# A change to a kernel

A Trainium2 kernel in Tile. Each change is traced through the code before it is run; then its result is given, and at the end why.

## The inputs

From the reference program:

~~~python
D_MODEL = 1024
BATCH = 1
SEQ = 1024
DEPTH = 1
DEC_BATCH = 8
DEC_SEQ = 8
PAST_LEN = 256
PAGE_SIZE = 128
GDN_HEADS = 4
GDN_DK = 128
GDN_DV = 128
GDN_QKV = GDN_HEADS * (2 * GDN_DK + GDN_DV)
CONV_W = 4
GDN_CHUNK = 64
NSA_HEADS = 8
NSA_KV_HEADS = 2
NSA_HD = 64
NSA_REP = NSA_HEADS // NSA_KV_HEADS
CMP_LEN = 32
CMP_STRIDE = 16
SEL_BLOCK = 64
N_SEL = 16
WINDOW = 512
Q_BLOCK = 128
SAMPLE_Q_BLOCK = 1
NSA_KV_W = 2 * NSA_KV_HEADS * NSA_HD
MIX_W = GDN_HEADS * GDN_DV + NSA_HEADS * NSA_HD
D_FF = (8 * D_MODEL + 3 * 256 - 1) // (3 * 256) * 256
IN_SIZES = (GDN_QKV, GDN_HEADS, GDN_HEADS, GDN_HEADS * GDN_DV,
            NSA_HEADS * NSA_HD, NSA_KV_W, NSA_KV_W, NSA_KV_W, 3 * NSA_HEADS)
IN_SPLITS = tuple(int(s) for s in np.cumsum(IN_SIZES)[:-1])
N_IN = sum(IN_SIZES)
NEG_INF = -1e30
FORCE_BONUS = 1e4
EPS = 1e-6
kernel_name = "hybrid_gdn_nsa_decode_step"
~~~

The reference program's inputs, by name, type and shape:

~~~text
x_prompt: float32 [1, 1024, 1024]
x_sample: float32 [8, 8, 1024]
cache_cmp_kv: float32 [1, 20, 128, 2, 2, 64]
cache_slc_kv: float32 [1, 20, 128, 2, 2, 64]
page_table: int32 [8, 2]
cache_win_kv: float32 [1, 8, 256, 2, 2, 64]
state_gdn: float32 [1, 8, 4, 128, 128]
state_conv: float32 [1, 8, 3, 1536]
norm_mix: float32 [1, 1024]
w_in: float32 [1, 1024, 3360]
conv_w: float32 [1, 4, 1536]
gdn_a_log: float32 [1, 4]
gdn_dt_bias: float32 [1, 4]
gdn_norm: float32 [1, 128]
nsa_cmp_w: float32 [1, 32, 2, 64, 64]
nsa_cmp_pe: float32 [1, 32, 2, 64]
nsa_norm: float32 [1, 64]
w_out: float32 [1, 1024, 1024]
norm_ffn: float32 [1, 1024]
w_ffn_in: float32 [1, 1024, 5632]
w_ffn_out: float32 [1, 2816, 1024]
norm_final: float32 [1024]
~~~

## The kernel

This version passes the check below. Parts that the changes do not touch are left out, as marked.

~~~python
from contextlib import ExitStack
import concourse.bass as bass
import concourse.tile as tile
from concourse import mybir
from concourse._compat import with_exitstack
from concourse.masks import make_identity
F32 = mybir.dt.float32
F32R = mybir.dt.float32r
I32 = mybir.dt.int32
BF16 = mybir.dt.bfloat16
AF = mybir.ActivationFunctionType
OP = mybir.AluOpType
PSUM = bass.MemoryType.PSUM
DRAM = bass.MemoryType.DRAM
D = 1024
# ... lines 16 to 31 left out
class Piece:
    def __init__(self, name, t0, nt, samples):
# ... lines 34 to 37 left out
        self.sub = self.n // k
        self.subs = [(i * self.sub, self.sub) for i in range(k)]
        self.tiles = [(t, i * 128, 128) for i, t in enumerate(range(t0, t0 + nt))]
        if samples:
            self.tiles.append((8, self.np, NS))
class Filler:
    def __init__(self):
        self.gens, self.left, self.on = [], 0.0, False
    def add(self, gen):
        self.gens.append(gen)
        return gen
    def run(self, us):
        self.left += us
        while self.left > 0 and self.gens:
            self._step()
        self.left = min(self.left, 0.0)
    def drain(self, gen=None):
        while self.gens and (gen is None or gen in self.gens):
            self._step()
    def _step(self):
        self.on = True
        try:
            self.left -= next(self.gens[0])
        except StopIteration:
            self.gens.pop(0)
        self.on = False
class TwoPools:
    EARLY = ("sc", "B", "D", "A", "ia", "ix", "ixT", "itmp", "xz", "egs", "E0", "kn0", "vb0", "am0", "aT0", "qd0")
    def __init__(self, early):
        self.early, self.late = early, None
    def tile(self, shape, dtype, name, tag=None, bufs=1):
        return (self.early if tag in self.EARLY else self.late).tile(shape, dtype, name=name, tag=tag or name, bufs=bufs)
# ... lines 70 to 73 left out
def hybrid_step(ctx, tc, I, O, NA=4):
    nc = tc.nc
    A = Piece("a", 0, NA, False)
    B = Piece("b", NA, 8 - NA, True)
# ... lines 78 to 81 left out
    wpool = ctx.enter_context(tc.tile_pool(name="wpool", bufs=1))
    small = ctx.enter_context(tc.tile_pool(name="small", bufs=1))
    psum = ctx.enter_context(tc.tile_pool(name="psum", bufs=1, space=PSUM))
    ctx.enter_context(nc.allow_low_precision("exact hi/lo parts of float32 operands"))
    ctx.enter_context(nc.allow_non_contiguous_dma("small strided loads"))
    fl = Filler()
    def mm(*a, **k):
        if fl.on:
# ... lines 90 to 94 left out
    fill = fl.run
# ... lines 96 to 109 left out
    def rsqrt(out, ss, scale, eps, n, tag="rs"):
        t = small.tile([128, 16], F32, name="rs_t", tag=tag, bufs=4)
# ... lines 112 to 147 left out
    def x_rows(t, c0=0, c1=D):
        if t < 8:
            return I["x_prompt"][0, t * 128:(t + 1) * 128, c0:c1]
        return I["x_sample"].rearrange("s t c -> (s t) c")[:, c0:c1]
    def sumsq(src, ss, m, width):
        scr = small.tile([128, width], F32, name="sq", tag=f"sq{width}", bufs=1)
        nc.scalar.activation(scr[0:m], src, AF.Square, accum_out=ss)
    def norm(xt, m, gb, out, dump, ss=None):
        if ss is None:
            ss = small.tile([128, 1], F32, name="n_ss", tag="n_ss", bufs=4)
            nc.scalar.activation(dump[0:m], xt[0:m], AF.Square, accum_out=ss[0:m])
        r = small.tile([128, 1], F32, name="n_r", tag="n_r", bufs=4)
# ... lines 160 to 162 left out
    def parts_T(out, m, hi, lo, c0, ps=pd, st=None):
        for q in range(2):
            if ps is pf:
# ... lines 166 to 171 left out
            split(hi[:, 4 * q:4 * q + 4, c0:c0 + m], lo[:, 4 * q:4 * q + 4, c0:c0 + m], v)
        if st is not None and m == NS:
            beside(st, hi[:, :, c0:c0 + m], lo[:, :, c0:c0 + m])
# ... lines 175 to 178 left out
    def make_hT(P, pool, xpool, dpool, tag, bufs):
# ... lines 180 to 183 left out
        for t, c0, m in P.tiles:
            xt = xpool.tile([128, D], F32, name="xt", tag=tag, bufs=bufs)
            nc.sync.dma_start(xt[0:m], x_rows(t))
            dump = dpool.tile([128, D], BF16, name="dump", tag="dump", bufs=1)
            norm(xt, m, gb0[0], xt, dump)
            ready.append((xt, m, hi, lo, c0, pf if P is B else pd, st))
            parts_T(*ready.pop(0))
        return hi, lo, st
    def right(name):
        return tc.alloc_tile_pool(name=name, bufs=1, side="right", reuse_waits="tile")
    hb, ha, hs = right("hb"), right("ha"), right("hs")
    gb0 = []
    x0 = tc.alloc_tile_pool(name="x0", bufs=1, reuse_waits="tile")
    def first_rows():
        hi = ha.tile([128, 8, A.n], F32R, name="hT", tag="hT", bufs=1)
        lo = ha.tile([128, 8, A.n], F32R, name="lT", tag="lT", bufs=1)
        xs = [x0.tile([128, D], F32, name="xt", tag=f"x{i}", bufs=1) for i in range(A.nt)]
        nc.sync.dma_start(xs[0], x_rows(A.t0))
# ... lines 202 to 206 left out
        for i in range(4):
            raws.append(load_raw([(I["w_in"][0, 256 * i:256 * i + 256, C_SLC:C_SLC + 256], 0)], 2, 256, "wt", x0, f"w{i}"))
            if i:
                nc.sync.dma_start(xs[i], x_rows(A.t0 + i))
        gb = small.tile([128, D], F32, name="gb", tag="gb", bufs=1)
        gb0.append(gb)
# ... lines 213 to 217 left out
        def norm_in(i):
            dump = x0.tile([128, D], BF16, name="dump", tag="dump", bufs=1)
            return norm(xs[i], 128, gb, xs[i], dump)
        def cols(i):
            parts_T(xs[i], 128, hi, lo, 128 * i, pm)
        def selection(i):
# ... lines 224 to 230 left out
            o = (A.t0 + i) * 128
# ... lines 232 to 249 left out
    after = tc.issue_after(last.ins if hasattr(last, "ins") else last)
# ... lines 251 to 323 left out
    for i in range(2):
        cw_row = small.tile([4, 768], F32, name="cw_row", tag="xn", bufs=2)
# ... lines 326 to 349 left out
    kvm = tc.alloc_tile_pool(name="kvm", bufs=1)
# ... lines 351 to 361 left out
    gg, dcs, eds, egs, bes = (kvm.tile([128, 9, 4], F32, name=n) for n in ("gg", "dcs", "eds", "egs", "bes"))
# ... lines 363 to 380 left out
    def in_proj(P, hT, pool, pool1):
        hi, lo, st_ = hT
        w_in = I["w_in"][0]
        def feature(c0, evac):
            w = [load_w([(w_in[512 * k:512 * k + 512, c0:c0 + 128], 0)], 4, 128, "wi") for k in range(2)]
            for s0, ns in P.subs:
                acc = pd()
                for k in range(8):
                    wh, wl = w[k // 4]
                    mm3(acc[:, 0:ns], wh[:, k % 4], wl[:, k % 4], hi[:, k, s0:s0 + ns], lo[:, k, s0:s0 + ns],
                        k == 0, k == 7)
                    if k == 7:
                        evac(s0, ns, acc)
                    yield pe_us(3 * ns)
        def token(parts, n, evac):
            w = [load_w([(w_in[256 * k:256 * k + 256, c0:c0 + m], c) for c0, m, c in parts], 2, n, "wt")
                 for k in range(4)]
            for t, c0, m in P.tiles:
                acc = pd()
                for k in range(8):
# ... lines 401 to 403 left out
                    else:
                        rows(acc, n, hi[:, k, c0:c0 + m], lo[:, k, c0:c0 + m], wh[:, k % 2], wl[:, k % 2],
                             k == 0, k == 7)
                    if k == 7:
# ... lines 408 to 412 left out
                        evac(t, c0, m, acc)
                    yield pe_us((2 if m == NS else 3) * n)
        def evac_small(t, c0, m, acc):
# ... lines 416 to 434 left out
        def part1():
            yield from token([(C_WIN, 256, 0), (C_NG, 24, 256), (C_BA, 8, 280)], 288, evac_small)
            nx = 3 + P.np + (11 * NSEQ if P.samples else 0)
            ny = nx - 3
            for f in range(12):
# ... lines 440 to 444 left out
                def evac(s0, ns, acc, xp=xp, xs=xs):
                    npr = min(ns, P.np - s0)
                    nc.scalar.activation(xp[:, 3 + s0:3 + s0 + npr], acc[:, 0:npr], AF.Copy)
# ... lines 448 to 450 left out
                yield from feature(C_QKV + 128 * f, evac)
# ... lines 452 to 460 left out
                th = xp[:, 0:ny]
                nc.scalar.activation(th, y, AF.Tanh)
                nc.vector.scalar_tensor_tensor(y, th, 1.0, y, op0=OP.add, op1=OP.mult)
# ... lines 464 to 469 left out
            for q in range(2):
                def evac(t, c0, m, acc, q=q):
                    th = pool1.tile([128, 256], F32, name="gth", tag="gth", bufs=2)
                    nc.scalar.activation(th[0:m], acc[0:m, 0:256], AF.Tanh, scale=0.5)
                    nc.vector.tensor_scalar(th[0:m], th[0:m], 0.5, 0.5, op0=OP.mult, op1=OP.add)
                    nc.vector.tensor_tensor(th[0:m], acc[0:m, 0:256], th[0:m], op=OP.mult)
                    nc.sync.dma_start(gs_d[row0(t):row0(t) + m, 256 * q:256 * q + 256], th[0:m])
                yield from token([(C_GATE + 256 * q, 256, 0)], 256, evac)
        def part2():
            if P is B:
                yield from token([(C_SLC, 256, 0)], 256, lambda t, c0, m, acc: kv_evac("s", t, m, acc))
            def cmp_evac(t, c0, m, acc):
# ... lines 482 to 486 left out
            yield from token([(C_CMP, 256, 0)], 256, cmp_evac)
            for f in range(4):
                qt = pool.tile([128, P.n], F32, name="qt", tag="y", bufs=2)
                def evac(s0, ns, acc, qt=qt, f=f):
                    nc.scalar.activation(qt[:, s0:s0 + ns], acc[:, 0:ns], AF.Copy, scale=qsc[:, f:f + 1])
                yield from feature(C_NQ + 128 * f, evac)
# ... lines 493 to 509 left out
    def token_scalars(P):
# ... lines 511 to 513 left out
        def tmp(w, name):
            return small.tile([128, 5, w], F32, name=name, tag=name, bufs=1)[:, 0:n]
# ... lines 516 to 539 left out
        nc.vector.tensor_tensor(gg[:, t0:t1], z, bc(nega[:, None, :], [128, n, 4]), op=OP.mult)
        for a, b, m, U, same in ((t0, min(t1, 8), 128, umr, bc(ones, [128, 128])), (8, t1, NS, um_sr, same_s)):
            if a < b:
                w = 4 * (b - a)
                p = pm(name="pdc")
                g = gg[0:m, a:b].rearrange("p t h -> p (t h)")
# ... lines 546 to 551 left out
                dT = small.tile([32, 128], F32, name="dT", tag="sq128", bufs=1)
# ... lines 553 to 573 left out
    def u4(pool, name, bufs=1, p=128, n=512, tag=None):
# ... lines 575 to 578 left out
    def gdn_G(gp, t, m):
# ... lines 580 to 582 left out
        for i in (1, 0, 2):
            x = gp.tile([128, 4, 128], F32, name="sc", tag="sc" if i else "B", bufs=2 if i else 1)
            nc.sync.dma_start(x[:, :, 0:m], sT_d[4 * i:4 * i + 4, :, row0(t):row0(t) + m].rearrange("f p t -> p f t"))
            sc.append(x)
# ... lines 587 to 595 left out
        pwT = u4(gp, "pwT", tag="A")
# ... lines 597 to 601 left out
        ss = small.tile([128, 8], F32, name="ss", tag="ss8", bufs=2)
        kn, vb = (u4(gp, n, tag=f"{n}{par}") for n in ("kn", "vb"))
        for i, (x, dst) in enumerate(((kr, kn), (qT, None), (vr, vb))):
# ... lines 605 to 611 left out
            if dst is not None:
                nc.scalar.activation(dst[0:m], p[0:m], AF.Copy)
        r = small.tile([128, 8], F32, name="r8", tag="r8", bufs=2)
        rsqrt(r[0:m], ss[0:m], 1.0, EPS, 8)
        br = small.tile([128, 8], F32, name="br", tag="br", bufs=2)
# ... lines 617 to 633 left out
        be = small.tile([128, 4], F32, name="be", tag="be", bufs=4)
        nc.vector.tensor_tensor(be[0:m], bes[0:m, t], br[0:m, 4:8], op=OP.mult)
        nc.vector.tensor_tensor(h4(vb, m), h4(vb, m), bc(br[0:m, 0:4, None], [m, 4, 128]), op=OP.mult)
        rq = small.tile([128, 8], F32, name="rq", tag="rq", bufs=4)
# ... lines 638 to 732 left out
    def gdn_out(gp, t, m, po, rq):
        gs = u4(gp, "gs", tag="gs")
        nc.sync.dma_start(gs[0:m], gs_d[row0(t):row0(t) + m])
        ss = small.tile([128, 4], F32, name="oss", tag="oss", bufs=2)
# ... lines 737 to 739 left out
        r = small.tile([128, 4], F32, name="orr", tag="orr", bufs=2)
        rsqrt(r[0:m], ss[0:m], 1.0 / 128, EPS, 4)
        nc.vector.tensor_tensor(r[0:m], r[0:m], rq[0:m, 0:4], op=OP.mult)
        on = u4(gp, "on", tag="nw")
# ... lines 744 to 783 left out
    def gdn_sample(gp, R, xz):
# ... lines 785 to 787 left out
        def state(s):
            x = gp.tile([128, 4, 128], F32, name="Ss", tag=("B", "E0", "E1")[s % 3])
# ... lines 790 to 800 left out
        wq = gp.tile([128, 4, NSEQ, 2, TS], F32, name="wq", tag="A", bufs=1)
# ... lines 802 to 824 left out
        vn = u4(gp, "vn", tag="A")
# ... lines 826 to 851 left out
    def gdn_start(pool, tiles):
        gp = TwoPools(pool)
        t, c0, m = tiles[0]
        R = gdn_G(gp, t, m)
        return gp, (R, gdn_blocks(gp, R))
    def gdn(name, tiles, start):
        nonlocal gz, Zf_s
        gp, before = start
# ... lines 860 to 872 left out
        for t, c0, m in tiles[1:]:
# ... lines 874 to 894 left out
    def compress_prompt(pool, n0, n):
        cwt = load_cmpw(pool, "cmpw")
        s0 = n0 // 8 * 8
        cmpT = pool.tile([128, 2, 8, 2, n0 + n + 1 - s0], F32, name="cmpT", tag="cmpT", bufs=1)
        for t in range(s0 // 8, (n0 + n + 1) // 8):
            st = pool.tile([128, 256], F32, name="cst", tag="cst", bufs=2)
            nc.sync.dma_start(st, kv_rows("c", t).rearrange("t c g d -> t (c g d)"))
            cmp_T(st, cmpT, 8 * t - s0)
# ... lines 903 to 910 left out
        compress(cwt, cmpT, n0 - s0, n, evac)
# ... lines 912 to 962 left out
    def pieces(nt, front):
        k = -(-(front + 128 * nt) // 512)
        out, c = [], 0
        for i in range(k):
            w = 128 * (nt // k + (1 if i >= k - nt % k else 0)) + (front if i == 0 else 0)
            out.append((c, w))
# ... lines 969 to 993 left out
    def attention(tiles, name, after=None):
        ap_ = tc.alloc_tile_pool(name="ap" + name, bufs=1, reuse_waits="tile")
        t_end = tiles[-1][0] + 1
        for g in range(2):
# ... lines 998 to 1007 left out
            for t, c0, m in tiles:
                attend(ap_, g, t, KV)
                if after is not None and (g, t) == EARLY_AT:
                    after()
        ap_.release()
    def attend(ap_, g, t, KV):
# ... lines 1014 to 1023 left out
        sums4 = small.tile([128, 4, 3], F32, name="sums", tag="sums", bufs=2)
        branches = [("s", 0, t + 1, ramp, 896 - 128 * t), ("w", w0 * 128, t + 1 - w0, wramp, 512 - 128 * (t - w0))]
        for hp in range(2):
            pt = {}
            for j in range(2):
# ... lines 1029 to 1031 left out
                mx = small.tile([128, 8], F32, name="mx", tag="mx", bufs=3)
# ... lines 1033 to 1061 left out
                nm = small.tile([128, 3], F32, name="nm", tag="nm", bufs=3)
                co = small.tile([128, 2], F32, name="co", tag="co", bufs=3)
# ... lines 1064 to 1079 left out
            for br, k0, nt, base, b0 in branches:
                for i in range(nt):
                    jobs.append((br, i, 128, KV[br][1][:, k0 // 128 + i].rearrange("p e d -> p (e d)")))
            acc = pacc()
            groups, i = [], 0
            while i < len(jobs):
                k = 2 if jobs[i][0] != "c" else 1
                groups.append(jobs[i:i + k])
# ... lines 1088 to 1095 left out
            for gi, two in enumerate(groups):
# ... lines 1097 to 1111 left out
                ready.append((gi, ph, pl))
# ... lines 1113 to 1128 left out
        f = small.tile([128, 4], F32, name="fsel", tag="fsel", bufs=2)
# ... lines 1130 to 1134 left out
    def nsa_out(pool, t, m, osb, h0, nh):
# ... lines 1136 to 1138 left out
        ss = small.tile([128, 8], F32, name="ss8", tag="ss8n", bufs=2)
        nc.vector.tensor_reduce(ss[0:m, 0:nh], sq[0:m].rearrange("p (h d) -> p h d", h=nh), axis=mybir.AxisListType.X,
                                op=OP.add)
        r = small.tile([128, 8], F32, name="r8n", tag="r8n", bufs=2)
# ... lines 1143 to 1147 left out
    def sample_attention(sp):
# ... lines 1149 to 1210 left out
        for a in range(4):
# ... lines 1212 to 1232 left out
                        nc.tensor.transpose(pk[:, 256 * s + 128 * i:256 * s + 128 * i + 128],
                                            kv[br, s, i][:, 0:128], ident)
                kT = sp.tile([128, 512], F32, name="skT", tag="skT", bufs=SB)
                nc.scalar.activation(kT, pk, AF.Copy)
                fill(0.6)
                p = pm(name="sps")
                for s in range(2):
                    nc.tensor.matmul(p[:, 0:256], qpad[:, 2 * a + s], kT[:, 256 * s:256 * s + 256],
                                     start=s == 0, stop=s == 1)
                for s in range(2):
                    nc.tensor.matmul(p[:, 256:320], qpad[:, 2 * a + s], KnT[br], start=s == 0, stop=s == 1)
                st = sp.tile([128, 384], F32, name="sst" + br, tag="sst" + br, bufs=SB)
                nc.gpsimd.memset(st[:, 320:384], 0.0)
                nc.vector.tensor_tensor_reduce(out=st[:, 0:256], in0=p[:, 0:256], in1=base if br == "s" else wbase,
                                               scale=1.0, scalar=NEG,
                                               op0=OP.add, op1=OP.max, accum_out=mx[:, 2 * bi:2 * bi + 1])
                nc.vector.tensor_tensor_reduce(out=st[:, 256:320], in0=p[:, 256:320],
                                               in1=nbase[:, a].rearrange("p s t -> p (s t)"), scale=1.0,
                                               scalar=mx[:, 2 * bi:2 * bi + 1], op0=OP.add, op1=OP.max,
                                               accum_out=mx[:, 2 * bi + 1:2 * bi + 2])
                sc[br] = (st, mx[:, 2 * bi + 1:2 * bi + 2], bi)
            fill(0.6)
            p = pm(name="sps")
            for s in range(2):
                nc.tensor.matmul(p[:, 0:128], qpad[:, 2 * a + s], ckT_s, start=s == 0, stop=s == 1)
            st = sp.tile([128, 128], F32, name="sstc", tag="sstc", bufs=SB)
            nc.vector.tensor_tensor_reduce(out=st, in0=p[:, 0:128], in1=cbase[:, a].rearrange("p s n -> p (s n)"),
                                           scale=1.0, scalar=NEG, op0=OP.add, op1=OP.max, accum_out=mx[:, 0:1])
            sc["c"] = (st, mx[:, 0:1], 0)
            for br in "csw":
                st, cur, bi = sc[br]
                nc.vector.tensor_tensor(nm[:, bi:bi + 1], cur, nslope, op=OP.mult)
                e = st if br == "c" else st[:, 0:320]
                nc.scalar.activation(e, e, AF.Exp, scale=slope, bias=nm[:, bi:bi + 1], accum_out=sums[:, bi:bi + 1])
            co = sp.tile([128, 3], F32, name="sco", tag="sco", bufs=SB)
            nc.vector.reciprocal(co, sums)
            nc.vector.tensor_tensor(co, co, gcol[:, a], op=OP.mult)
            pT = {}
            for br in "csw":
                st, cur, bi = sc[br]
                nc.vector.tensor_scalar(st, st, co[:, bi:bi + 1], None, op0=OP.mult)
                fill(0.8)
                pp = pm(name="spp")
                if br == "c":
                    nc.tensor.transpose(pp[:, 0:128], st, ident)
                    t_ = sp.tile([128, 128], F32, name="spTc", tag="spTc", bufs=SB)
                    nc.scalar.activation(t_, pp[:, 0:128], AF.Copy)
                else:
                    for i in range(3):
                        nc.tensor.transpose(pp[:, 128 * i:128 * i + 128], st[:, 128 * i:128 * i + 128], ident)
                    t_ = sp.tile([128, 384], F32, name="spT" + br, tag="spT" + br, bufs=SB)
                    nc.scalar.activation(t_[:, 0:256], pp[:, 0:256], AF.Copy)
                    nc.vector.tensor_copy(t_[:, 256:384], pp[:, 256:384])
                pT[br] = t_
            fill(0.8)
            for s in range(2):
                o = oacc[:, (2 * a + s) * 64:(2 * a + s) * 64 + 64]
                mms = [(cv_s, pT["c"][:, 64 * s:64 * s + 64])]
                for br in "sw":
                    for i in range(2):
                        mms.append((kv[br, s, i][:, 128:256], pT[br][:, 128 * i + 64 * s:128 * i + 64 * s + 64]))
                    mms.append((Vn[br][:, 128:256], pT[br][:, 256 + 64 * s:256 + 64 * s + 64]))
                for i, (l, r) in enumerate(mms):
                    nc.tensor.matmul(o, l, r, start=i == 0, stop=i == len(mms) - 1)
        oT = sp.tile([128, 8, NS], F32, name="soT", tag="soT", bufs=1)
        nc.scalar.activation(oT.rearrange("p h (s t) -> p h s t", t=TS),
                             oacc.rearrange("p (s h t) -> p h s t", s=NSEQ, h=8), AF.Copy)
        osb = sp.tile([128, 512], F32, name="sosb", tag="sosb", bufs=1)
        for g in range(2):
            po = pm(name="spo")
            for r in range(4):
                nc.tensor.transpose(po[0:NS, 64 * r:64 * r + 64], oT[64 * g:64 * g + 64, 4 * g + r],
                                    ident[64 * g:64 * g + 64, 64 * g:64 * g + 64])
            nc.scalar.activation(osb[0:NS, 256 * g:256 * g + 256], po[0:NS, 0:256], AF.Copy)
        nsa_out(sp, 8, NS, osb, 0, 8)
    def dense(P, side):
        n = P.n
        psd = pd
        def pool_(nm, sd=side):
            return tc.alloc_tile_pool(name=nm + P.name, bufs=1, side=sd, reuse_waits="tile")
# ... lines 1313 to 1319 stand in the diff
        for t, c0, m in P.tiles:
            for q in range(2):
                mt = (gp_ if P is A else lp_).tile([128, 512], F32, name="mt", tag="gh" if q else "gl", bufs=5 if P is A else 2)
                nc.sync.dma_start(mt[0:m], mix_d[row0(t):row0(t) + m, 512 * q:512 * q + 512])
                gcol = gdn_gcol if q == 0 else nsa_gcol
                pt = (psd if P is A else pf)(name="pt")
                for k in range(4):
                    tp(pt[:, k * m:k * m + m], mt[0:m, 128 * k:128 * k + 128],
                                        ident[0:m, 0:m])
                v = pt[:, 0:4 * m].rearrange("p (k m) -> p k m", k=4)
                h_ = mh[:, 4 * q:4 * q + 4, c0:c0 + m]
                l_ = ml[:, 4 * q:4 * q + 4, c0:c0 + m]
                nc.scalar.activation(h_, v, AF.Copy, scale=gcol)
                nc.vector.scalar_tensor_tensor(l_, v, gcol, h_.bitcast(F32), op0=OP.mult, op1=OP.subtract)
                if m == NS and q == 1:
                    beside(ms, mh[:, :, c0:c0 + m], ml[:, :, c0:c0 + m])
                yield pe_us(8 * m)
        x1 = {}
        def add_rows(t, m, cs, acc):
            n = cs.stop - cs.start
            nc.vector.tensor_tensor(x1[t][0:m, cs], acc[0:m, 0:n], x1[t][0:m, cs], op=OP.add)
            if m == NS:
                nc.vector.tensor_tensor(x1[t][0:m, cs], acc[m:2 * m, 0:n], x1[t][0:m, cs], op=OP.add)
        ss4 = small.tile([128, 5, 4], F32, name="f_ss4", tag="f_ss4", bufs=1)
        def squares(t, m, i, q, cs, dump):
            nc.scalar.activation(dump, x1[t][0:m, cs], AF.Square, accum_out=ss4[0:m, i, q:q + 1])
        def total(m, i, n):
            s1 = small.tile([128, 1], F32, name="f_s", tag="n_ss", bufs=4)
            nc.vector.tensor_reduce(s1[0:m], ss4[0:m, i, 0:n], axis=mybir.AxisListType.X, op=OP.add)
            return s1
        for t, c0, m in P.tiles:
            x1[t] = xp_.tile([128, D], F32, name=f"x1{t}", tag=f"x1{t}", bufs=1)
            nc.sync.dma_start(x1[t][0:m], x_rows(t))
        for q, kh in ((q, kh) for q in range(2) for kh in range(2)):
            cs = slice(512 * q, 512 * q + 512)
            w = [load_w([(I["w_out"][0, 128 * k:128 * k + 128, cs], 0)], 1, 512, "wo") for k in range(4 * kh, 4 * kh + 4)]
            for t, c0, m in P.tiles:
                acc = psd("acc_o")
                for i in range(4):
                    wh, wl = (x[:, 0] for x in w[i])
                    k = 4 * kh + i
                    if m == NS:
                        rows_s(acc, 512, ms[:, k], wh, wl, i == 0, i == 3)
                    else:
                        rows(acc, 512, mh[:, k, c0:c0 + m], ml[:, k, c0:c0 + m], wh, wl, i == 0, i == 3)
# ... lines 1365 to 1372 stand in the diff
        hl = mp_.tile([128, 8, n], F32R, name="hl", tag="ml", bufs=1)
        hs_ = mp_.tile([128, 8, 2 * NS], F32R, name="hs_", tag="ms", bufs=1) if P.samples else None
        def norms(c0_, c1_):
            for t, c0, m in P.tiles:
# ... lines 1377 to 1382 stand in the diff
            y = ys[i // 2][0:m, i % 2] if i < 4 else ys[1][0:m, 2]
            squares(t, m, i, q, cs, y[:, cs])
            if q == 0:
                return
            r = small.tile([128, 1], F32, name="f_r", tag="n_r", bufs=4)
            s1 = total(m, i, 2)
            rsqrt(r[0:m], s1[0:m], 1.0 / D, EPS, 1, "rsd")
            nc.vector.scalar_tensor_tensor(y, x1[t][0:m], r[0:m], gf[0:m], op0=OP.mult, op1=OP.mult)
            dst = O["y_p"][0, t * 128:(t + 1) * 128] if t < 8 else O["y_s"].rearrange("s t c -> (s t) c")
            nc.sync.dma_start(dst, y)
# ... lines 1393 to 1401 stand in the diff
                gs = gp_.tile([128, 2 * NS], F32R, name="gs", tag="gs", bufs=5) if P.samples else None
                wg = [load_w([(w1[512 * k:512 * k + 512, 128 * f:128 * f + 128], 0)], 4, 128, "wg") for k in range(2)]
# ... lines 1404 to 1410 stand in the diff
                        acc = psd("acc_f")
                        for k in range(8):
                            wh, wl = w[k // 4]
                            mm3(acc[:, 0:ns], wh[:, k % 4], wl[:, k % 4], hh[:, k, s0:s0 + ns], hl[:, k, s0:s0 + ns],
                                k == 0, k == 7)
                            if k < 7:
                                yield pe_us(3 * ns)
                        ac.append(acc)
                        if w is wg:
                            yield pe_us(3 * ns)
                    th = gp_.tile([128, P.sub], F32, name="th", tag="th", bufs=2)[:, 0:ns]
                    nc.scalar.activation(th, ac[0][:, 0:ns], AF.Tanh, scale=0.5)
                    nc.vector.scalar_tensor_tensor(th, th, 1.0, ac[0][:, 0:ns], op0=OP.add, op1=OP.mult)
                    nc.vector.scalar_tensor_tensor(th, th, 0.5, ac[1][:, 0:ns], op0=OP.mult, op1=OP.mult)
                    split(gh[:, s0:s0 + ns], gl[:, s0:s0 + ns], th)
                    if P.samples and s0 + ns == n:
                        beside(gs, gh[:, P.np:n], gl[:, P.np:n])
                    yield pe_us(3 * ns)
                gts.append((gh, gl, gs))
            if final:
                gf = bcast_row(I["norm_final"], "gf", small, "gb")
                ys = [mp_.tile([128, k, D], F32, name="ys", tag=g, bufs=1) for k, g in ((2, "mh"), (3, "ml"))]
            def load(q):
                r0 = 128 * f0
                return [load_w([(w2[r0 + 128 * i:r0 + 128 * i + 128, 512 * q:512 * q + 512], 0)], 1, 512, "wd")
                        for i in range(nf)]
            ws = [load(q) for q in range(2)] if final else None
            for q, tile_ in ([(q, x) for x in sorted(P.tiles, key=lambda x: x[2]) for q in range(2)] if final else
                             [(q, x) for q in range(2) for x in P.tiles]):
                t, c0, m = tile_
                cs = slice(512 * q, 512 * q + 512)
                if final:
                    w = ws[q]
                elif c0 == 0:
                    w = load(q)
                acc = psd("acc_d")
                for i in range(nf):
                    wh, wl = (x[:, 0] for x in w[i])
                    gh, gl, gs = gts[i]
                    if m == NS:
                        rows_s(acc, 512, gs, wh, wl, i == 0, i == nf - 1)
                    else:
                        rows(acc, 512, gh[:, c0:c0 + m], gl[:, c0:c0 + m], wh, wl, i == 0, i == nf - 1)
                    if i == nf - 1:
                        add_rows(t, m, cs, acc)
                        if final:
                            finish(t, m, c0 // 128, q, cs)
                    yield pe_us(1024 if m == NS else 1536)
        gp_.release()
        mp_.release()
        xp_.release()
        if P is B:
            lp_.release()
    def conv_states():
        pst = pd(name="pst")
        for i in range(2):
            srows = small.tile([24, 768], F32, name="srows", tag="xn", bufs=2)
            nc.sync.dma_start(srows, I["state_conv"][0, :, :, 768 * i:768 * i + 768].rearrange("s j c -> (s j) c"))
            for f in range(6):
                c = 24 * (6 * i + f)
                tp(pst[:, c:c + 24], srows[:, 128 * f:128 * f + 128], ident[0:24, 0:24])
        nc.vector.tensor_copy(stT, pst[:, 0:288].rearrange("p (f j) -> p f j", f=12))
    def conv_out(pool):
        for i in range(3):
            cno = pool.tile([27, 512], F32, name="cno", tag="y", bufs=2)
            p = pd(name="pcn")
            for f in range(4 * i, 4 * i + 4):
                tp(p[0:27, 128 * (f % 4):128 * (f % 4) + 128], cn[:, f], ident)
            nc.scalar.activation(cno, p[0:27], AF.Copy)
            c = slice(512 * i, 512 * i + 512)
            nc.sync.dma_start(O["conv_p"][0, 0, :, c], cno[0:3])
            nc.sync.dma_start(O["conv_s"][0, :, :, c].rearrange("s j c -> (s j) c"), cno[3:27])
    def with_pool(name, f, *a):
        pool = tc.alloc_tile_pool(name=name, bufs=1, reuse_waits="tile")
        f(pool, *a)
        pool.release()
    stT = consts.tile([128, 12, 24], F32, name="stT")
    pidx = page_index()
    a1, a2 = in_proj(A, hT, ha, hs)
    for _ in a1:
        pass
    fl.add(a2)
    hT = make_hT(B, hb, small, hs, "xn", 2)
    hs.release()
    with_pool("cpa", compress_sample)
    token_scalars(A)
    def project_b():
        ha.release()
        conv_states()
        ib = right("ib")
        b1, b2 = in_proj(B, hT, ib, ib)
        yield from b1
        def rest():
            conv_out(ib)
            for i, us in enumerate(b2):
                yield us
                if i == HOLD:
                    break
            def rest2():
                yield from b2
                ib.release()
# ... lines 1512 to 1518 stand in the diff
    with_pool("cpp", compress_prompt, 0, 8 * NA - 1)
    geb = tc.alloc_tile_pool(name="geb", bufs=1, reuse_waits="tile")
    start = []
    def start_b():
        fl.drain(pb)
        token_scalars(B)
        start.append(gdn_start(geb, B.tiles))
    attention(A.tiles, "a", start_b)
    fl.drain()
    fl.add(later[0])
    nc.gpsimd.dma_start(sm_d, gates[0:NS, 8])
    da = dense(A, "right")
    fl.add(da)
    gdn("b", B.tiles, start[0])
    nc.gpsimd.dma_start(O["gdn_p"][0, 0].rearrange("h k v -> k h v"), S[0])
    for s in range(NSEQ):
        nc.gpsimd.dma_start(O["win_s"][0, s, 0:248], I["cache_win"][0, s, 8:256])
    while len(fl.gens) > 1:
        fl._step()
# ... lines 1538 to 1544 stand in the diff
_INS = [("x_prompt", "x_prompt"), ("x_sample", "x_sample"), ("cache_cmp", "cache_cmp_kv"), ("cache_slc", "cache_slc_kv"),
        ("page_table", "page_table"), ("cache_win", "cache_win_kv"), ("state_gdn", "state_gdn"),
        ("state_conv", "state_conv"), ("norm_mix", "norm_mix"), ("w_in", "w_in"), ("conv_w", "conv_w"),
        ("gdn_a_log", "gdn_a_log"), ("gdn_dt_bias", "gdn_dt_bias"), ("gdn_norm", "gdn_norm"), ("cmp_w", "nsa_cmp_w"),
        ("cmp_pe", "nsa_cmp_pe"), ("nsa_norm", "nsa_norm"), ("w_out", "w_out"), ("norm_ffn", "norm_ffn"),
        ("w_ffn_in", "w_ffn_in"), ("w_ffn_out", "w_ffn_out"), ("norm_final", "norm_final")]
_OUTS = [("y_p", (1, 1024, 1024)), ("y_s", (8, 8, 1024)), ("cmp_p", (1, 1, 1024, 2, 2, 64)),
         ("cmp_s", (1, 8, 8, 2, 2, 64)), ("slc_p", (1, 1, 1024, 2, 2, 64)), ("slc_s", (1, 8, 8, 2, 2, 64)),
         ("win_p", (1, 1, 512, 2, 2, 64)), ("win_s", (1, 8, 256, 2, 2, 64)), ("gdn_p", (1, 1, 4, 128, 128)),
         ("gdn_s", (1, 8, 4, 128, 128)), ("conv_p", (1, 1, 3, 1536)), ("conv_s", (1, 8, 3, 1536))]
def kernel(**inputs):
    import numpy as _np
    import concourse.bacc as _bacc
    from concourse.bass_utils import run_bass_kernel_spmd as _run
    nc = _bacc.Bacc("TRN2", target_bir_lowering=False, num_devices=1)
    arrays, I, O = {}, {}, {}
    for short, name in _INS:
        a = _np.ascontiguousarray(inputs[name])
        arrays[f"in_{short}"] = a
        I[short] = nc.dram_tensor(f"in_{short}", a.shape, mybir.dt.from_np(a.dtype), kind="ExternalInput").ap()
    for short, shape in _OUTS:
        O[short] = nc.dram_tensor(f"out_{short}", shape, F32, kind="ExternalOutput").ap()
    with tile.TileContext(nc) as tc:
        hybrid_step(tc, I, O)
    r = _run(nc, [arrays], core_ids=[0])
    return tuple(r.results[0][f"out_{short}"] for short, _ in _OUTS)
~~~

## The check

Each version is built for the chip and then run in the instruction-level simulator with its race detector on. The run must end, and the outputs must be finite and agree with the reference within bounds. A version can fail by a data race, a semaphore race, a deadlock, NaN or inf, wrong values, a read of memory that it has not written, or a refusal by the build. The simulator fills memory that was never written with NaN and refuses most reads of bytes that still belong to an earlier tile. Tile gives a tile its slot at its first write; tiles of one tag take their slots in the order in which the code first writes them, while other ready work may be reordered; a deadlock over slots is found when the kernel is built.

## Change 1, to the kernel above

~~~diff
--- before.py
+++ after.py
@@ -1313,7 +1313,7 @@
         lp_ = small if P is A else pool_("ld")
         xp_ = pool_("x1")
         mp_ = pool_("mh")
-        gp_ = pool_("gg", "right")
+        gp_ = pool_("gg", "right") if P is A else None
         mh = mp_.tile([128, 8, n], F32R, name="mh", tag="mh", bufs=1)
         ml = mp_.tile([128, 8, n], F32R, name="ml", tag="ml", bufs=1)
         ms = mp_.tile([128, 8, 2 * NS], F32R, name="ms", tag="ms", bufs=1) if P.samples else None
@@ -1365,8 +1365,8 @@
                     if i == 3:
                         add_rows(t, m, cs, acc)
                         if P is B and kh:
-                            th = gp_.tile([128, 2 * P.sub], BF16, name="th", tag="th", bufs=2)
-                            squares(t, m, c0 // 128, q, cs, th[0:m, 0:512])
+                            dump = lp_.tile([128, 512], BF16, name="dump", tag="dump", bufs=1)
+                            squares(t, m, c0 // 128, q, cs, dump[0:m])
                     yield pe_us(1024 if m == NS else 1536)
         gb = bcast_row(I["norm_ffn"], "gb", lp_, "gb")
         hh = mp_.tile([128, 8, n], F32R, name="hh", tag="mh", bufs=1)
@@ -1377,6 +1377,8 @@
                 if c0_ <= c0 < c1_:
                     xn = small.tile([128, D], F32, name="xn", tag="xn", bufs=2)
                     norm(x1[t], m, gb, xn, xn, total(m, c0 // 128, 2) if P is B else None)
+                    if P is B:
+                        fill(3.0)
                     parts_T(xn, m, hh, hl, c0, st=hs_)
                     yield pe_us(16 * m)
         def finish(t, m, i, q, cs):
@@ -1393,9 +1395,15 @@
         w1 = I["w_ffn_in"][0]
         w2 = I["w_ffn_out"][0]
         ys = None
+        if P is B:
+            yield from norms(0, P.sub)
+            fl.drain()
+            gp_ = pool_("gg", "right")
         for f0, nf in FF_CHUNKS:
             gts = []
             final = f0 + nf == NFF
+            if final and P is A:
+                held.append(f0)
             for f in range(f0, f0 + nf):
                 gh = gp_.tile([128, n], F32R, name="gh", tag="gh", bufs=5)
                 gl = gp_.tile([128, n], F32R, name="gl", tag="gl", bufs=5)
@@ -1404,7 +1412,7 @@
                 wu = [load_w([(w1[512 * k:512 * k + 512, D_FF + 128 * f:D_FF + 128 * f + 128], 0)], 4, 128, "wu")
                       for k in range(2)]
                 for s0, ns in P.subs if f or P is B else ((0, 256), (256, P.n - 256)):
-                    if f == 0:
+                    if f == 0 and (P is A or s0):
                         yield from norms(-(-s0 // 128) * 128, s0 + ns)
                     ac = []
                     for w in (wg, wu):
@@ -1512,7 +1520,7 @@
                 hb.release()
             later.append(rest2())
         fl.add(rest())
-    later = []
+    later, held = [], []
     pb = fl.add(project_b())
     gdn("a", A.tiles, gdn_start(tc.alloc_tile_pool(name="gea", bufs=1, reuse_waits="tile"), A.tiles))
     fl.drain(a2)
@@ -1538,7 +1546,8 @@
     with_pool("cpb", compress_prompt, 8 * NA - 1, 64 - 8 * NA)
     attention(B.tiles[:-1], "b")
     with_pool("sp", sample_attention)
-    fl.drain()
+    while not held:
+        fl._step()
     kvm.release()
     for _ in dense(B, "left"):
         pass
~~~

### Trace

**Step 1. The hunks.**
- Hunk 1: `gp_` (pool "gg", right side) is made at the start for A only. B begins with None.
- Hunk 2: B's squares in the w_out stage dump into a new `lp_` tile, tag "dump", [128,512] BF16, bufs 1. It was a `gp_` tile, tag "th".
- Hunk 3: B's `norms` calls `fill(3.0)` between the norm and `parts_T`.
- Hunk 4: B runs `norms(0, P.sub)`, drains the filler, then makes `gp_`. A appends to `held` when its final chunk begins.
- Hunk 5: at f == 0, B calls `norms` only for s0 > 0.
- Hunk 6: `held` is created.
- Hunk 7: the full drain after sample attention becomes `while not held: fl._step()`. `kvm.release()` and `dense(B, "left")` follow.

**Step 2. Is `gp_` used while None?**
B's `mt` comes from `lp_` through `(gp_ if P is A else lp_)`, and the squares dump now comes from `lp_` too. `gh`, `gl`, `gs` and `th` come after `gp_ = pool_("gg", "right")`. The assignments are all inside `dense`, which is a generator with its own locals. No None is reached.

**Step 3. The new dump operand.**
`dump[0:m]` is [m,512] BF16 in SBUF, written by a ScalarE activation whose input `x1[t][0:m, cs]` is also [m,512]. No one reads it. The operand is legal. Five tiles rotate through one slot, each released by its own activation.

**Step 4. Do B's norms cover every tile once?**
B has NA = 4, so np = 512 and n = 576. The left-out lines choose k; with two subs, sub = 288. `norms(0, 288)` takes c0 = 0, 128, 256. The later call has s0 = 288: -(-288//128)*128 = 384, up to 576, which takes 384 and 512. All five tiles are covered. For s0 = 0 the call is skipped in the loop, and the early call stands in for it. `c0_ <= c0 < c1_` closes this.

**Step 5. Pool stack order.**
A holds x1, mh and gg on the right. B opens ld, x1 and mh on the left. A's tail releases gg, mh, x1 during B's fills or in `fl.drain()`. Only then does B open gg on the right, so both stacks stay last-in first-out. A's `lp_` is `small` and is not released.

**Step 6. Space.**
Together A holds x1 16384, mh and ml 32768, and gg about 24 KiB. B's left side holds x1 20480, mh 40960 and ld about 13 KiB. The constants, wpool and all of `small` are partly left out, so the total cannot be formed.

**Step 7. Can `fl._step()` meet an empty list, or step itself?**
If da has ended, `held` was filled before its end, so the loop does not step. B is iterated directly and is not in `fl.gens`, so `fill` inside it never re-enters B. This closes.

**Step 8. What of A is still to come when B starts?**
`held.append(f0)` stands before the final chunk's `gh` tiles. If the loop in hunk 7 did the last step, A has stopped in the first yields of that chunk. Its gate and up products, `gf`, `ys`, the down products and every `finish` call come later, inside `fill(3.0)` or `fl.drain()`. A and B are now interleaved for the first time, so every tag in `small` that both use needs a look.

**Step 9. Shared tag "gb".**
A's norm_ffn `gb` was last read in A's norms. A's `gf` takes the slot next. B's norm_ffn `gb` is in its own `lp_` (pool "ld"). B's `gf` comes after the drain. The order is A gb, A gf, B gf, each finished before the next is needed, so this tag is safe.

**Step 10. Shared tags "xn", "n_r", "n_ss".**
A no longer uses "xn" in its final chunk. "n_r" and "n_ss" have 4 buffers and values read promptly within one norm or finish. Neither of these two is kept across the other piece's work.

**Step 11. Shared tag "f_ss4".**
`ss4 = small.tile([128, 5, 4], F32, name="f_ss4", tag="f_ss4", bufs=1)` is made once per `dense` call: one slot, two long-lived tiles. When does A first write its tile? In the w_out stage `squares` is guarded by `if P is B and kh`. In `norms`, A passes None as ss. So A writes only in `finish`, in the final chunk, after `held`.

B first writes in the w_out stage, q = 0, kh = 1, tile 0: column [0,0,0]. That stage contains no `fill`, so with A stopped at `held`, B's is the first write in code order and B's tile takes the only slot.

**Step 12. When does B's tile let go?**
B reads it in `norms` through `total(m, c0 // 128, 2)`, for tiles 0 to 2 before the drain and 3 and 4 after it. B's own `finish` then writes it again by `squares(t, m, i, q, cs, y[:, cs])` and reads it by `total(m, i, 2)` in B's final chunk. The release depends on all of these, so the slot is held until B's last finish.

**Step 13. Can B get that far while A's square waits?**
A's first `finish` needs the slot, so its activation waits for B's last `total`. A's second half then computes y from `x1[t]`; those reads cannot finish before `total` of A. B's gg is placed on the right after A's three pools go, so it starts where A's x1 (16384 bytes, the outermost) lay. B's gg needs gh 5·576·4 = 11520 and gl 11520, plus gs and th, about 27.9 KB. It covers A's x1 and part of A's mh region. B's gate tiles wait for A's x1 readers to end.

The ring is: A squares → B's last ss4 read → B's final down products → B's gh/gl writes → A's x1 and ys release → A's finish → A squares. Reordering ready work does not break it, since every edge is a slot or data dependence.

**Step 14. Could A have passed this point earlier?**
The fills in gdn("b"), attention("b") and sample attention also step A. If they carried A through its finish calls, A's ss4 would come first and be freed. The visible sample fills are a few microseconds per a. A has 22 feature blocks of 16·3·512 columns plus the down products, hundreds of microseconds at 2.4 GHz. The fills in gdn and attention are left out, so this escape is not excluded. The loop and the new `fill(3.0)` only have a purpose with A unfinished.

**Step 15. Weighing.**
Pool order, norm coverage and dump are sound. Space is undetermined. The single "f_ss4" slot, taken by B while A's finish still needs it, gives a cycle that does not depend on timing once A is held at its final chunk. The forecast is a slot deadlock, found when the kernel is built.

Verdict before the run: it deadlocks (chance of passing: 15 in 100).

### Result

The version deadlocked.

~~~text
DeadlockException: Deadlock detected!
Tile gf_20194 (needed by I-20195, InstDMACopy from kernel.py::177) is waiting for a slot of tag 'gb' of pool 'small' (bufs=1); all of that tag's slots are held by gf_15998.
Tile f_ss4_7706 (needed by I-16034, InstActivation from kernel.py::1345) is waiting for a slot of tag 'f_ss4' (without tag= or offset=, a tile's tag is its name) of pool 'small' (bufs=1); all of that tag's slots are held by f_ss4_15398.
Tile wgr_16467 (needed by I-16468, InstDMACopy from kernel.py::118) is waiting for a slot of tag 'wr' of pool 'wpool' (bufs=2); all of that tag's slots are held by wur_16338, wur_16344.
Tile wuh_16340 (needed by I-16341, InstActivation from kernel.py::124) is waiting for a slot of tag 'wh' of pool 'wpool' (bufs=6); all of that tag's slots are held by wgh_16141, wgh_16147, wgh_16328, wgh_16334, wuh_16153, wuh_16159.
If the tiles on a line above must be live at the same time, raise bufs= for their tag or give some of them another tag.
  line 1576, in kernel: with tile.TileContext(nc) as tc:
~~~

## Trying a fix

Steps 11 to 13 found it: f_ss4_7706 is A's tile, needed by its square I-16034, and f_ss4_15398 is B's, which holds the one slot. The gb, wr and wh lines follow. A repair can separate the two tiles; `lp_` already differs by piece.

~~~diff
--- before.py
+++ after.py
@@ -1341,5 +1341,5 @@
             if m == NS:
                 nc.vector.tensor_tensor(x1[t][0:m, cs], acc[m:2 * m, 0:n], x1[t][0:m, cs], op=OP.add)
-        ss4 = small.tile([128, 5, 4], F32, name="f_ss4", tag="f_ss4", bufs=1)
+        ss4 = lp_.tile([128, 5, 4], F32, name="f_ss4", tag="f_ss4", bufs=1)
         def squares(t, m, i, q, cs, dump):
             nc.scalar.activation(dump, x1[t][0:m, cs], AF.Square, accum_out=ss4[0:m, i, q:q + 1])
~~~

A keeps its tile in `small`, B's moves to pool "ld", so A's squares wait for nothing of B and its `x1`, `gf` and `ys` can be released. B's `gf` then merely waits for A's. The new tile costs 80 bytes per partition before padding, while A's right-hand pools are alive; the space total cannot be formed. A numeric or race fault that the deadlock hid is the other risk. Both look smaller than the chance of success. Chance of passing: 83 in 100.

The patched version passed the check.

The run confirms that a separate slot for B's `ss4` ends the deadlock; the patched version was not run on a chip. The patch cures the fault, adds no order, and gives up none of the overlap, only a little room in "ld". The forecast's "A's squares wait for nothing of B" goes too far: both pieces still load weights through the shared `wpool`. A piece-specific tag in `small` is another place to mend.

## Why change 1 failed

The deciding rule is one slot given at the first write and kept until the last access; its first half comes from the check's description, and the message shows the slot held. In the kernel before the change, `fl.drain()` before `dense(B, "left")` put all of A's writes and reads of its `ss4` ahead of B's first write, so the two tiles could share one slot.

On a chip. The build stops while the instructions are being ordered, so no program exists and nothing reaches a chip.

The trace in hindsight. Steps 11 to 13 decided it.

Step 9 has a false clause: "each finished before the next is needed". In the failing version B's `gf` waits for A's, which never lets go. That endless hold follows from the ss4 ring; the patched version leaves the "gb" tag alone and passes.

Step 3's "Five tiles" counts one `q`; over both values of `q` ten dump tiles use the slot.

The recounted sums hold: 22 blocks, gh 11520 bytes, B's gg 27904.

Step 14's doubt is settled: the unseen fills did not carry A through its `finish`. Step 6's space doubt is settled by the patched version, which keeps the tag in `small`, adds a tile to "ld" and still fits. Step 13's placement of gg rests on left-out pool behaviour. The ring closes without it. B's `total` for tiles 3 and 4 writes a tile of tag "n_ss" after the drain, so in code order it comes after the "n_ss" tiles of A's `total`, and those need A's squares. B's last read of its `ss4` therefore cannot come before A's squares.

To carry over. When a change lets two calls of one generator overlap, list every tag both calls share in a common pool. Where the tiles live at one time can outnumber its `bufs`, check which call writes first and whether its last access can come without anything that waits for the other's first write.
